# A change to a kernel

A Trainium2 kernel in raw Bass. Each change is traced through the code before it is run; then its result is given, and at the end why.

## The inputs

From the reference program:

~~~python
D_MODEL = 1024
BATCH = 1
SEQ = 2048
DEPTH = 1
DEC_BATCH = 1
DEC_SEQ = 64
PAST_LEN = 512
CHUNK = 64
Q_BLOCK = 128
MIX_WIDTH = D_MODEL
GLA_WIDTH = MIX_WIDTH // 2
GLA_HEADS = 4
GLA_DV = GLA_WIDTH // GLA_HEADS
GLA_DK = GLA_DV // 2
GLA_KEY = GLA_HEADS * GLA_DK
GATE_RANK = 16
GATE_NORM = 16.0
SB_WIDTH = MIX_WIDTH - GLA_WIDTH
SB_HEADS = 8
SB_HD = SB_WIDTH // SB_HEADS
D_FF = 4 * D_MODEL
EPS = 1e-6
SPLITS = (GLA_KEY, GLA_KEY, GLA_WIDTH, GLA_WIDTH, GATE_RANK, SB_WIDTH, SB_WIDTH, SB_WIDTH)
IN_COLS = sum(SPLITS)
SPLIT_IDX = [int(i) for i in np.cumsum(SPLITS)[:-1]]
kernel_name = 'gla_stickbreaking_hybrid_stream_step'
_drawn_inputs = setup_inputs
def setup_inputs(seed: int = 0) -> dict:
    key = jax.random.key(seed)
    ks = jax.random.split(key, 20)
    f32 = jnp.float32
    nrm = lambda k, s, sc: jax.random.normal(k, s, f32) * sc
    return {
        'x_prompt': nrm(ks[0], (BATCH, SEQ, D_MODEL), 1.0),
        'x_sample': nrm(ks[1], (DEC_BATCH, DEC_SEQ, D_MODEL), 1.0),
        'cache_sb_k': nrm(ks[2], (DEPTH, DEC_BATCH, PAST_LEN, SB_HEADS, SB_HD), 1.0),
        'cache_sb_v': nrm(ks[3], (DEPTH, DEC_BATCH, PAST_LEN, SB_HEADS, SB_HD), 1.0),
        'state_gla': nrm(ks[4], (DEPTH, DEC_BATCH, GLA_HEADS, GLA_DK, GLA_DV), 0.5),
        'norm1_g': 1.0 + nrm(ks[5], (DEPTH, D_MODEL), 0.02),
        'w_in': nrm(ks[6], (DEPTH, D_MODEL, IN_COLS), D_MODEL ** -0.5),
        'w_a2': nrm(ks[7], (DEPTH, GATE_RANK, GLA_KEY), GATE_RANK ** -0.5),
        'b_a2': nrm(ks[8], (DEPTH, GLA_KEY), 0.1),
        'q_norm_g': 1.0 + nrm(ks[9], (DEPTH, SB_HD), 0.02),
        'k_norm_g': 1.0 + nrm(ks[10], (DEPTH, SB_HD), 0.02),
        'gla_norm_g': 1.0 + nrm(ks[11], (DEPTH, GLA_DV), 0.02),
        'w_out': nrm(ks[12], (DEPTH, MIX_WIDTH, D_MODEL), MIX_WIDTH ** -0.5),
        'norm2_g': 1.0 + nrm(ks[13], (DEPTH, D_MODEL), 0.02),
        'w_up': nrm(ks[14], (DEPTH, D_MODEL, D_FF), D_MODEL ** -0.5),
        'w_down': nrm(ks[15], (DEPTH, D_FF, D_MODEL), D_FF ** -0.5),
    }
def setup_inputs(seed=0):
    import zlib
    import numpy as np
    out = dict(_drawn_inputs(seed))
    spreads = {}
    factors = {'q_norm_g': 52.858, 'gla_norm_g': 6.638, 'norm2_g': 3.265}
    for name, (base, spread) in spreads.items():
        noise = np.random.default_rng([zlib.crc32(name.encode()), seed]).standard_normal(out[name].shape)
        drawn = base * np.exp(spread * noise) if base else spread * noise
        out[name] = __import__('jax').numpy.asarray(drawn.astype(out[name].dtype))
    for name, factor in factors.items():
        out[name] = (out[name] * factor).astype(out[name].dtype)
    return out
~~~

## The kernel

This version passes the check below. Parts that the changes do not touch are left out, as marked.

~~~python
from contextlib import ExitStack
import concourse.bass as bass
from concourse import mybir
F32 = mybir.dt.float32
F32R = mybir.dt.float32r
ALU = mybir.AluOpType
ACT = mybir.ActivationFunctionType
AX = mybir.AxisListType
P = 128
D = 1024
KC = D // P
SEQ, DEC, PAST = 2048, 64, 512
TILES = SEQ // P + 1
ROWS = TILES * P
KEYS = SEQ + PAST + P
NEW_KEY_COL = SEQ + PAST
GLA_HEADS, DK, DV = 4, 64, 128
SB_HEADS, HD = 8, 64
RANK = 16
GATE_NORM = 16.0
D_FF = 4 * D
EPS = 1e-6
NEG = -(2.0 ** 100)
CHUNK = 64
LEVELS = (32, 16, 8, 4, 2, 1)
C_GQK, C_GV, C_GATE, C_ALR, C_SQ, C_SK, C_SV = 0, 512, 1024, 1536, 1552, 2064, 2576
GROUP_COLS = (C_SQ, C_SK, C_SV, C_GATE, C_GQK, C_GV)
NG = len(GROUP_COLS)
FULL_BLOCKS = 3
BT = 4
LAST_BT = TILES - FULL_BLOCKS * BT
class Pool:
    def __init__(self, nc, tag):
        self.nc, self.tag, self.ctx, self.semaphores = nc, tag, ExitStack(), []
    def __enter__(self):
        return self
    def __exit__(self, *a):
        done = self.ctx.__exit__(*a)
        if self.semaphores:
            self.nc.clear_and_free_semaphores(self.semaphores)
            self.nc.all_engine_barrier()
        return done
    def sb(self, name, shape, dt=F32):
        return self.ctx.enter_context(self.nc.sbuf_tensor(f"{self.tag}_{name}", shape, dt))
    def ps(self, name, shape, dt=F32):
        return self.ctx.enter_context(self.nc.psum_tensor(f"{self.tag}_{name}", shape, dt))
    def sem(self, name):
        self.semaphores.append(self.nc.alloc_semaphore(f"{self.tag}_{name}"))
        return self.semaphores[-1]
    def sems(self, name, n):
        return [self.sem(f"{name}{i}") for i in range(n)]
    def block(self):
        return self.ctx.enter_context(self.nc.Block())
def raw(ap):
    return ap.bitcast(F32)
def stop_at(eng, sem, value, passed):
    eng.wait_ge(sem, value)
    eng.sem_inc(passed, 1)
def bcast_rows(ap, n):
    return bass.AP(tensor=ap.tensor, offset=ap.offset, ap=[[0, P], [1, n]])
def rows(ap, t, n=1):
    return ap[bass.ds(t * P, n * P), :]
def blocks_loop(eng, body):
    with eng.Fori(0, FULL_BLOCKS) as b:
        body(b, BT, False)
    body(FULL_BLOCKS, LAST_BT, True)
def phase_project(nc, x, cache_k, norm_g, w_in, w_a2, b_a2, qg, kg, ident, qT, kT, new_k, new_v, gqk, gv, sgate, la):
    with Pool(nc, "pj") as m:
# ... lines 69 to 98 left out
        NC = PAST // P
# ... lines 100 to 121 left out
        Q_, K_, V_, GATE_, LAST_ = 0, 1, 2, 3, 5
        TX_USES = 3 * BT + 2
        BANKS, RING = 4, 2
        def slots(nt):
            return [(g, j) for g in range(NG) for j in range(nt)]
        @block.sync
        def _(sp):
# ... lines 129 to 134 left out
            def load_x(b, j):
                sp.wait_ge(s_xn, b * BT + j + 1)
                sp.dma_start(xb[:, j % 2], rows(x, b * BT + j)).then_inc(s_x[j % 2], 16)
            def load_w(b, g, first=False):
                for a in range(2):
                    if not first:
                        sp.wait_ge(s_wl, b * 2 * NG + 2 * g - 1 + a)
                    sp.dma_start(wr[:, 4 * a:4 * a + 4], w_in[a * D // 2:(a + 1) * D // 2, GROUP_COLS[g]:GROUP_COLS[g] + 512]
                                 .rearrange("(c p) n -> p c n", p=P)).then_inc(s_wr[a], 16)
# ... lines 144 to 157 left out
            def body(b, nt, last):
# ... lines 159 to 164 left out
                for n in range(len(items) + 2):
                    if n < len(items) and items[n][1] == 1:
                        g = items[n][0]
                        if g + 2 < NG:
                            load_w(b, g + 2)
                        elif not last:
                            load_w(b + 1, g + 2 - NG)
                    if n < len(items) and not last:
                        g, j = items[n]
                        if g == LAST_ - 1 and j >= BT - 2:
                            load_x(b + 1, j - (BT - 2))
                        if g == LAST_ and 1 <= j < 3:
                            load_x(b + 1, j + 1)
                    if 1 <= n <= len(items):
                        g, j = items[n - 1]
                        sample = last and j == nt - 1
                        row = b * BT + j
                        drained = b * NG * BT + n + BANKS
# ... lines 183 to 194 left out
                    if n >= 2:
                        g, j = items[n - 2]
                        if g <= K_:
                            q = g * nt + j
                            stop_at(sp, s_ev, (b * 2 * BT + q + 1) * 2 + RING, s_passed)
                            col = NEW_KEY_COL if g == K_ and last and j == nt - 1 else (b * BT + j) * P
                            sp.dma_start((qT, kT)[g][:, :, bass.ds(col, P)].rearrange("h p k -> p h k"),
                                         raw(stT[:, q % 2])).then_inc(s_sd[q % 2], 16)
# ... lines 203 to 207 left out
        def _(pool):
# ... lines 209 to 214 left out
            def inverse_rms(b, j):
                t = b * BT + j
                stop_at(pool, s_sq, t + 1, s_pass)
                pool.tensor_scalar(ssx[:, j % 2, 1:2], ssx[:, j % 2, 0:1], 1.0 / D, EPS, ALU.mult, ALU.add).then_inc(s_r1, 1)
                pool.wait_ge(s_r1, t + 1)
                pool.tensor_tensor(ssx[:, j % 2, 2:3], ssx[:, j % 2, 1:2], half_pow[:, 0:1], ALU.pow).then_inc(s_rx, 1)
# ... lines 221 to 225 left out
            def body(b, nt, last):
# ... lines 227 to 229 left out
                for n in range(len(items) + 1):
# ... lines 231 to 242 left out
                    if n >= 1:
                        g, j = items[n - 1]
                        if g <= K_:
# ... lines 246 to 255 left out
                            pool.tensor_tensor(oo, nq[:, q % 2].rearrange("p (h d) -> p h d", d=HD),
                                               g64[:, g:g + 1].to_broadcast([P, SB_HEADS, HD]), ALU.mult).then_inc(s_qg, 1)
                    if n < len(items) and items[n][0] == LAST_ and not last:
                        inverse_rms(b + 1, items[n][1])
            blocks_loop(pool, body)
        @block.scalar
        def _(act):
            act.preload_act_table_set("natural_log_exp_and_others")
            def split_w(b, g, nt):
                act.wait_ge(s_pj, b * NG * BT + ((g - 1) * nt + BT if g > 1 else g * BT))
                for a in range(2):
                    act.wait_ge(s_wr[a], 16 * (b * NG + g + 1))
                    act.activation(wh[:, g % 2, 4 * a:4 * a + 4], wr[:, 4 * a:4 * a + 4], ACT.Copy).then_inc(s_wh, 1)
            def square(b, j):
                t = b * BT + j
                act.wait_ge(s_x[j % 2], 16 * (b * BT // 2 + j // 2 + 1))
                if j >= 2:
                    act.wait_ge(s_tx, b * TX_USES + 2 * (j - 1))
                else:
                    act.wait_ge(s_tx, b * TX_USES)
                act.activation(xn[:, j % 2], xb[:, j % 2], ACT.Square, accum_out=ssx[:, j % 2, 0:1]).then_inc(s_sq, 1)
            def high_halves(b, j):
                act.wait_ge(s_pj, b * NG * BT + min(j + 1, BT))
                for a in range(2):
                    act.wait_ge(s_tx, b * TX_USES + 2 * j + a + 1)
                    act.activation(xh[:, 4 * a:4 * a + 4, j * P:(j + 1) * P],
                                   tx[:, a].rearrange("p (c k) -> p c k", k=P), ACT.Copy).then_inc(s_xh, 1)
# ... lines 283 to 304 left out
            def body(b, nt, last):
# ... lines 306 to 320 left out
                for n in range(len(items) + 2):
# ... lines 322 to 343 left out
                    if n >= 2:
                        g, j = items[n - 2]
                        if g <= K_:
# ... lines 347 to 349 left out
                            for a in range(2):
                                act.wait_ge(s_tT, 2 * c + a + 1 + RING)
                                act.activation(stT[:, q % 2, 4 * a:4 * a + 4, :],
                                               tT[:, a].rearrange("p (h k) -> p h k", k=P), ACT.Copy).then_inc(s_ev, 1)
                    if n < len(items) and items[n][1] == 0:
                        g = items[n][0]
                        if g + 1 < NG:
                            split_w(b, g + 1, nt)
                        elif not last:
                            split_w(b + 1, 0, BT)
                    if n < len(items) and not last:
                        g, j = items[n]
                        if (g, j) == (LAST_ - 1, BT - 1):
# ... lines 363 to 371 left out
        def _(dve):
# ... lines 373 to 376 left out
            def split_w(b, g):
                for a in range(2):
                    dve.wait_ge(s_wh, b * 2 * NG + 2 * g + a + 1)
                    c = slice(4 * a, 4 * a + 4)
                    dve.tensor_tensor(wl[:, g % 2, c], wr[:, c], raw(wh[:, g % 2, c]), ALU.subtract).then_inc(s_wl, 1)
            def norm(b, j):
                dve.wait_ge(s_rx, b * BT + j + 1)
                dve.scalar_tensor_tensor(out=xn[:, j % 2], in0=xb[:, j % 2], scalar=ssx[:, j % 2, 2:3], in1=gb[:],
                                         op0=ALU.mult, op1=ALU.mult).then_inc(s_xn, 1)
            def low_halves(b, j):
                for a in range(2):
                    dve.wait_ge(s_xh, 2 * (b * BT + j) + a + 1)
                    dst = xh[:, 4 * a:4 * a + 4, j * P:(j + 1) * P]
                    dve.tensor_tensor(xl[:, 4 * a:4 * a + 4, j * P:(j + 1) * P],
                                      tx[:, a].rearrange("p (c k) -> p c k", k=P), raw(dst), ALU.subtract).then_inc(s_txf, 1)
# ... lines 392 to 402 left out
            def body(b, nt, last):
# ... lines 404 to 418 left out
                for n in range(len(items) + 1):
# ... lines 420 to 451 left out
                    if n >= 1:
                        g, j = items[n - 1]
                        if g <= K_:
# ... lines 455 to 457 left out
                            dve.tensor_tensor(stk[:, q % 2, :, 1, :], src.rearrange("p (h d) -> p h d", d=HD),
                                              raw(stk[:, q % 2, :, 0, :]), ALU.subtract).then_inc(s_ql, 1)
                    if n < len(items) and items[n][1] == 0:
                        g = items[n][0]
                        if g + 1 < NG:
                            split_w(b, g + 1)
                        elif not last:
                            split_w(b + 1, 0)
                    if n < len(items) and items[n][0] == LAST_ and not last:
                        j = items[n][1]
                        norm(b + 1, j)
# ... lines 469 to 472 left out
        def _(pe):
# ... lines 474 to 477 left out
            def transposes(b, j):
                pe.wait_ge(s_xn, b * BT + j + 1 + RING)
                for a in range(2):
                    pe.wait_ge(s_txf, b * TX_USES + 2 * j + a + 1)
                    for c in range(4):
                        k = 4 * a + c
                        mm = pe.transpose(tx[:, a, c * P:(c + 1) * P], xn[:, j % 2, k * P:(k + 1) * P], idt[:])
                    mm.then_inc(s_tx, 1)
# ... lines 486 to 498 left out
            def body(b, nt, last):
                for j in range(BT - 1, nt):
                    transposes(b, j)
                half = nt * P // 2
                for a in range(2):
                    if a == 0:
                        pe.wait_ge(s_txf, b * TX_USES + 2 * nt + RING)
                    for i, (w, xx) in enumerate(((wah, xh), (wah, xl), (wal, xh))):
                        for k in range(KC):
                            mm = pe.matmul(tx[:, a, 0:half], w[:, k, :], xx[:, k, a * half:(a + 1) * half],
                                           start=(i == 0 and k == 0), stop=(i == 2 and k == KC - 1))
                    mm.then_inc(s_tx, 1)
                for j in range(nt):
                    pe.wait_ge(s_txf, b * TX_USES + 2 * nt + RING + max(2, 1 + j))
                    pe.matmul(tx[:, j % 2, 0:256], alrT[0:RANK + 1, j * P:(j + 1) * P], wa2[0:RANK + 1, :],
                              start=True, stop=True).then_inc(s_tx, 1)
                items = slots(nt)
                for n in range(len(items) + 2):
                    if n < len(items):
                        g, j = items[n]
                        if j == 0:
                            pe.wait_ge(s_wl, b * 2 * NG + 2 * g + 2)
                        pe.wait_ge(s_bank, b * NG * BT + n + 1)
                        ts = slice(j * P, (j + 1) * P)
                        for i, (xx, w) in enumerate(((xh, wh), (xh, wl), (xl, wh))):
                            for k in range(KC):
                                mm = pe.matmul(pj[:, n % 4], xx[:, k, ts], w[:, g % 2, k, :],
                                               start=(i == 0 and k == 0), stop=(i == 2 and k == KC - 1))
                        mm.then_inc(s_pj, 1)
                        if g == LAST_ and j >= 1 and not last:
                            transposes(b + 1, j - 1)
                    if n >= 2:
                        g, j = items[n - 2]
                        if g <= K_:
                            q = g * nt + j
                            c = b * 2 * BT + q
                            pe.wait_ge(s_ql, c + 1)
                            for a in range(2):
                                pe.wait_ge(s_ev, 2 * c + a + 1)
                                for h in range(4):
                                    mm = pe.transpose(tT[:, a, h * P:(h + 1) * P],
                                                      raw(stk[:, q % 2, 4 * a + h]).rearrange("p a d -> p (a d)"), idt[:])
                                mm.then_inc(s_tT, 1)
            blocks_loop(pe, body)
NL = len(LEVELS)
DCOLS = (NL + 1) * P
SCOLS = NL * CHUNK + P
def right(ap, level):
    return ap.rearrange("p (n a l) -> p n a l", a=2, l=LEVELS[level])[:, :, 1, :]
def phase_gla(nc, gqk, gv, sgate, la, gla_g, state_in, ident, sum_mats, end_mat, score_mask, mix, new_state, pad_values, load_first):
    with Pool(nc, "gl") as m:
        idt = m.sb("idt", [P, P])
        ones = m.sb("ones", [P, DCOLS + P])
        am = m.sb("am", [P, DCOLS], F32R)
        ae = m.sb("ae", [P, P], F32R)
        mask = m.sb("mask", [P, SCOLS])
        gb = m.sb("gb", [P, GLA_HEADS, DV])
        half_pow = m.sb("half_pow", [P, GLA_HEADS])
        qk = m.sb("qk", [P, 2, 512])
        lat = m.sb("lat", [P, 2, 256])
        lah = m.sb("lah", [P, 2, 256], F32R)
        lal = m.sb("lal", [P, 2, 256], F32R)
        sg = m.sb("sg", [P, 2, 512])
        v = m.sb("v", [P, 2, 512])
        qkT = m.sb("qkT", [P, 2, 4, P])
        ex = m.sb("ex", [P, 2, 2, DCOLS])
        kx = m.sb("kx", [P, 2, 2, NL, P])
        qx = m.sb("qx", [P, 2, 2, NL, P])
        qb = m.sb("qb", [P, 2, 2, 3 * P])
        ken = m.sb("ken", [P, 2, 256])
        ke = m.sb("ke", [P, 2, 256])
        sm = m.sb("sm", [P, GLA_HEADS, SCOLS])
        st = m.sb("st", [P, 2, 2, 2, DV])
        o2 = m.sb("o2", [P, 512])
        ss4 = m.sb("ss4", [P, GLA_HEADS])
        ms4 = m.sb("ms4", [P, GLA_HEADS])
        r4 = m.sb("r4", [P, GLA_HEADS])
        on = m.sb("on", [P, 512])
        sgg = m.sb("sgg", [P, 3, 512])
        mo = m.sb("mo", [P, 2, 512])
        pt = m.ps("pt", [P, 512])
        pd = m.ps("pd", [P, 2, 512])
        pn = m.ps("pn", [P, 512])
        psc = m.ps("psc", [P, 2, 512])
        po = m.ps("po", [P, 512])
        pu = m.ps("pu", [P, 512])
        names = ("c", "cs", "tr", "trq", "trk", "d", "dx", "kx", "qx", "qb", "n", "nx", "ke", "sgg",
                 "ua", "st", "sc", "sm", "lv", "as", "lh", "ll", "o", "sq", "ss", "ms", "r", "on", "mo")
        (s_c, s_cs, s_tr, s_trq, s_trk, s_d, s_dx, s_kx, s_qx, s_qb, s_n, s_nx, s_ke, s_sgg,
         s_ua, s_st, s_sc, s_sm, s_lv, s_as, s_lh, s_ll, s_o, s_sq, s_ss, s_ms, s_r, s_on, s_mo) = [m.sem(n) for n in names]
        s_in, s_v, s_md = m.sems("in", 2), m.sems("v", 2), m.sems("md", 2)
        s_pass_sp, s_pass_pe, s_pass_pool = m.sem("pass_sp"), m.sem("pass_pe"), m.sem("pass_pool")
        s_am, s_vz, s_hin, s_hv = m.sem("am"), m.sem("vz"), m.sem("hin"), m.sem("hv")
        s_si, s_so, s_sp = m.sem("si"), m.sem("so"), m.sem("sp")
        block = m.block()
        LAST = TILES - 1
        def pipeline(eng, slot):
            slot(0, 0, (1,), False)
            slot(0, 1, (1, 2), False)
            with eng.Fori(0, (LAST - 2) // 2) as i:
                slot(i + 1, 0, (3, 1, 2), False)
                slot(i + 1, 1, (3, 1, 2), False)
            slot(LAST // 2, 0, (3, 1, 2), False)
            slot(LAST // 2, 1, (3, 2), True)
            slot(LAST // 2 + 1, 0, (3,), False)
        def before(h, p, n):
            q = p - n
            h = h + q // 2
            return h, q % 2, h * 2 + q % 2
        @block.sync
        def _(sp):
            sp.dma_start(idt[:], ident).then_inc(s_c, 16)
            sp.dma_start(ones[:, 0:DCOLS], sum_mats).then_inc(s_c, 16)
            sp.dma_start(ones[:, DCOLS:DCOLS + P], end_mat).then_inc(s_c, 16)
            sp.dma_start(mask[:], score_mask).then_inc(s_c, 16)
            for h in range(GLA_HEADS):
                sp.dma_start(gb[:, h], bcast_rows(gla_g, DV)).then_inc(s_c, 16)
            def load(h, p):
                t = h * 2 + p
                for dst, src in ((qk, gqk), (lat, la), (sg, sgate)):
                    sp.dma_start(dst[:, p], rows(src, t)).then_inc(s_in[p], 16)
            load(0, 0)
            load(0, 1)
            def slot(h, p, stages, sample):
                t = h * 2 + p
                if 1 in stages:
                    if 3 in stages:
                        sp.wait_ge(s_o, 4 * (t - 1))
                    sp.dma_start(v[:, p], rows(gv, t)).then_inc(s_v[p], 16)
                if sample:
                    sp.wait_ge(s_st, 4 * LAST)
                    ns = st[:, LAST % 2, 0]
                    sp.dma_start(new_state[0].rearrange("(a b) k v -> (b k) a v", b=2), ns).then_inc(s_so, 16)
                    sp.wait_ge(s_so, 16)
                    sp.dma_start(ns, state_in.rearrange("(a b) k v -> (b k) a v", b=2)).then_inc(s_si, 16)
                if 3 in stages:
                    h2, p2, t2 = before(h, p, 2)
                    sp.wait_ge(s_mo, t2 + 1)
                    sp.dma_start(mix[bass.ds(t2 * P, P), 0:512], mo[:, p2]).then_inc(s_md[p2], 16)
                if 1 in stages and 2 in stages and not (isinstance(h, int) and h * 2 + p >= LAST):
                    sp.wait_ge(s_qb, 2 * t)
                    sp.wait_ge(s_ke, t)
                    stop_at(sp, s_sgg, t, s_pass_sp)
                    h1, p1, t1 = before(h, p, -1)
                    load(h1, p1)
            sp.wait_ge(s_vz, 1)
            load_first(sp, s_hin, s_hv)
            pipeline(sp, slot)
            sp.wait_ge(s_hin, 80)
            sp.wait_ge(s_hv, 48)
            sp.wait_ge(s_st, 4 * LAST + 2)
            sp.dma_start(new_state[1].rearrange("(a b) k v -> (b k) a v", b=2), st[:, LAST % 2, 1]).then_inc(s_so, 16)
            sp.wait_ge(s_so, 32)
            sp.wait_ge(s_md[0], 16 * (TILES // 2 + 1))
            sp.wait_ge(s_md[1], 16 * (TILES // 2))
        @block.tensor
        def _(pe):
            pe.wait_ge(s_c, 128)
            pe.wait_ge(s_am, 2)
            def stage1(h, p):
                t = h * 2 + p
                pe.wait_ge(s_in[p], 48 * (h + 1))
                pe.wait_ge(s_trq, t)
                pe.wait_ge(s_trk, t)
                for c in range(4):
                    mm = pe.transpose(pt[:, c * P:(c + 1) * P], qk[:, p, c * P:(c + 1) * P], idt[:])
                mm.then_inc(s_tr, 1)
                pe.wait_ge(s_ll, t + 1)
                for a in range(2):
                    for i, (lo, hi) in enumerate(((0, 512), (512, DCOLS))):
                        pe.wait_ge(s_dx, 4 * t + 2 * a + i - 1 if a or i else 4 * t)
                        pe.matmul(pd[:, i, 0:hi - lo], lah[:, p, a * P:(a + 1) * P], am[:, lo:hi], start=True, stop=False)
                        pe.matmul(pd[:, i, 0:hi - lo], lal[:, p, a * P:(a + 1) * P], am[:, lo:hi],
                                  start=False, stop=True).then_inc(s_d, 1)
                pe.wait_ge(s_nx, t)
                pe.matmul(pn[:, 0:256], ae[:], lah[:, p, :], start=True, stop=False)
                pe.matmul(pn[:, 0:256], ae[:], lal[:, p, :], start=False, stop=True).then_inc(s_n, 1)
            def chunk_update(p, c):
                for hd in range(GLA_HEADS):
                    a, half = hd // 2, slice(64 * (hd % 2), 64 * (hd % 2) + 64)
                    tok = slice(CHUNK * c, CHUNK * c + CHUNK)
                    mm = pe.matmul(pu[half, a * DV:(a + 1) * DV], ke[tok, p, hd * DK:(hd + 1) * DK],
                                   v[tok, p, hd * DV:(hd + 1) * DV], start=True, stop=True)
                mm.then_inc(s_ua, 1)
            def scores(h, p, t, a):
                halves = (slice(0, 64), slice(64, 128))
                pe.wait_ge(s_sm, 4 * t + 2 * a)
                for i in range(NL):
                    for e, half in enumerate(halves):
                        pe.matmul(psc[:, e, i * CHUNK:(i + 1) * CHUNK], kx[half, p, a, i, :], right(qx[half, p, a, i, :], i),
                                  start=True, stop=True)
                for e, half in enumerate(halves):
                    pe.matmul(psc[:, e, NL * CHUNK:SCOLS], qkT[half, p, 2 + a, :], qkT[half, p, a, :],
                              start=True, stop=True).then_inc(s_sc, 1)
            def outputs(h, p, t, hd):
                a, half = hd // 2, slice(64 * (hd % 2), 64 * (hd % 2) + 64)
                dst = po[:, hd * DV:(hd + 1) * DV]
                pe.wait_ge(s_as, 4 * t + hd + 1)
                pe.wait_ge(s_o, 4 * t + hd)
                pe.matmul(dst, sm[:, hd, NL * CHUNK:SCOLS], v[:, p, hd * DV:(hd + 1) * DV], start=True, stop=False)
                pe.matmul(dst, qb[half, p, a, 0:P], st[half, p, 0, a], start=False, stop=False)
                pe.matmul(dst, qb[half, p, a, P:2 * P], st[half, p, 1, a], start=False, stop=True).then_inc(s_o, 1)
            def slot(h, p, stages, sample):
                if 2 in stages:
                    h1, p1, t = before(h, p, 1)
                    pe.wait_ge(s_kx, 2 * t + 1)
                    pe.wait_ge(s_qx, 2 * t + 1)
                    scores(h1, p1, t, 0)
                    pe.wait_ge(s_v[p1], 16 * (h1 + 1))
                    pe.wait_ge(s_ke, t + 1)
                    stop_at(pe, s_st, 4 * t, s_pass_pe)
                    chunk_update(p1, 0)
                    pe.wait_ge(s_kx, 2 * t + 2)
                    pe.wait_ge(s_qx, 2 * t + 2)
                    scores(h1, p1, t, 1)
                    stop_at(pe, s_st, 4 * t + 2, s_pass_pe)
                    chunk_update(p1, 1)
                if 1 in stages:
                    stage1(h, p)
                if 2 in stages:
                    pe.wait_ge(s_on, t)
                    pe.wait_ge(s_qb, 2 * t + 2)
                    if sample:
                        pe.wait_ge(s_si, 16)
                    for hd in range(GLA_HEADS):
                        outputs(h1, p1, t, hd)
            pipeline(pe, slot)
        @block.scalar
        def _(act):
            act.preload_act_table_set("natural_log_exp_and_others")
            act.wait_ge(s_c, 128)
            act.activation(am[:], ones[:, 0:DCOLS], ACT.Copy).then_inc(s_am, 1)
            act.activation(ae[:], ones[:, DCOLS:DCOLS + P], ACT.Copy).then_inc(s_am, 1)
            def slot(h, p, stages, sample):
                if 3 in stages:
                    h2, p2, t2 = before(h, p, 2)
                    act.wait_ge(s_o, 4 * (t2 + 1))
                    act.wait_ge(s_ss, t2)
                    act.activation(o2[:], po[:], ACT.Square).then_inc(s_sq, 1)
                if 1 in stages:
                    t = h * 2 + p
                    act.wait_ge(s_tr, t + 1)
                    if 3 in stages:
                        act.wait_ge(s_o, 4 * (t - 1))
                    act.activation(qkT[:, p, 0:2], pt[:, 0:2 * P].rearrange("p (c k) -> p c k", k=P), ACT.Copy,
                                   scale=DK ** -0.5).then_inc(s_trq, 1)
                    for a in range(2):
                        for i, (lo, hi) in enumerate(((0, 512), (512, DCOLS))):
                            act.wait_ge(s_d, 4 * t + 2 * a + i + 1)
                            act.activation(ex[:, p, a, lo:hi], pd[:, i, 0:hi - lo], ACT.Exp, scale=1.0 / GATE_NORM).then_inc(s_dx, 1)
                    act.wait_ge(s_n, t + 1)
                    act.activation(ken[:, p], pn[:, 0:256], ACT.Exp, scale=1.0 / GATE_NORM).then_inc(s_nx, 1)
            pipeline(act, slot)
        @block.vector
        def _(dve):
            dve.memset(pad_values, 0.0).then_inc(s_vz, 1)
            dve.memset(st[:, 0, 0], 0.0).then_inc(s_sp, 1)
            dve.memset(qb[:], 0.0).then_inc(s_sp, 1)
            dve.wait_ge(s_sp, 2)
            dve.wait_ge(s_c, 128)
            def new_states(h, p, t, c, sample):
                dve.wait_ge(s_ua, 2 * t + c + 1)
                for a in range(2):
                    src = st[:, p, c, a]
                    dst = st[:, p, 1, a] if c == 0 else st[:, 1 - p, 0, a]
                    end = NL * P + CHUNK * c + CHUNK - 1
                    dve.scalar_tensor_tensor(out=dst, in0=src, scalar=ex[:, p, a, end:end + 1], in1=pu[:, a * DV:(a + 1) * DV],
                                             op0=ALU.mult, op1=ALU.add).then_inc(s_st, 1)
            def masked(t, hd):
                dve.wait_ge(s_sc, 4 * t + hd + 1)
                if not isinstance(t, int) or t > 0:
                    dve.wait_ge(s_o, 4 * t + hd - 3)
                dve.tensor_tensor(sm[:, hd], psc[:, hd % 2], mask[:], ALU.mult).then_inc(s_sm, 1)
            def level_sums(t, pair):
                for i in range(NL):
                    for e in range(2):
                        hd = 2 * pair + e
                        if i == 0:
                            dve.wait_ge(s_sm, 4 * t + hd + 1)
                        else:
                            dve.wait_ge(s_lv, (t * 2 + pair) * 2 * (NL - 1) + 2 * (i - 1) + e + 1)
                        whole = sm[:, hd, NL * CHUNK:SCOLS]
                        part = sm[:, hd, i * CHUNK:(i + 1) * CHUNK].rearrange("p (n l) -> p n l", l=LEVELS[i])
                        dve.tensor_tensor(right(whole, i), right(whole, i), part, ALU.add).then_inc(s_as if i == NL - 1 else s_lv, 1)
            def slot(h, p, stages, sample):
                if 2 in stages:
                    h1, p1, t = before(h, p, 1)
                    if sample:
                        dve.wait_ge(s_si, 16)
                    masked(t, 0)
                    masked(t, 1)
                    new_states(h1, p1, t, 0, sample)
# ... lines 791 to 857 left out
def attention_operands(m):
    kt = m.sb("kt", [P, 2, KEYS], F32R)
    qh = m.sb("qh", [P, 2, ROWS], F32R)
    ql = m.sb("ql", [P, 2, ROWS], F32R)
    v = m.sb("v", [P, 2, KEYS // P, HD])
    return kt, qh, ql, v
def load_head(sp, operands, h, p, qT, kT, new_v, cache_v, s_in, s_v):
    kt, qh, ql, v = operands
    def head(ap):
        return ap[bass.ds(h, 1)].rearrange("o p k -> p (o k)")
# ... lines 868 to 876 left out
def attention_units():
    units = []
    for t in range(TILES):
        lo, n = (0, t + 1) if t < TILES - 1 else (SEQ // P, PAST // P + 1)
        if n <= 8:
            units.append((t, lo, n, True, True))
        else:
            low = n // 2
            units.append((t, lo + low, n - low, True, False))
            units.append((t, lo, low, False, True))
    return units
def phase_attention(nc, operands, qT, kT, new_v, cache_v, ident, diag_mask, mix, w_out, wh, wl):
    units = [(p, *u) for p in range(2) for u in attention_units()]
    NU = len(units)
    LEAD = 4
# ... lines 892 to 894 left out
    NGR = first_group[NU]
    tiles_done = [sum(x[5] for x in units[:u]) for u in range(len(units) + 1)]
    NT = 2 * TILES
    with Pool(nc, "sb") as m:
# ... lines 899 to 919 left out
        def place(u, ring, turn=NU):
            return u % turn % ring
        def last_in(u, ring, turn=NU):
            v = u - 1
            while place(v, ring, turn) != place(u, ring, turn):
                v -= 1
            return max(v + 1, 0)
        def turns(eng, slot):
            def unit(s, last):
                return lambda k: s - k if 0 <= s - k and not (last and s - k >= NU) else None
            for s in range(LEAD):
                slot(0, s, unit(s, False))
            with eng.Fori(0, SB_HEADS // 2 - 1) as i:
                for s in range(LEAD, NU + LEAD):
                    slot(i, s, unit(s, False))
            for s in range(LEAD, NU + LEAD):
                slot(SB_HEADS // 2 - 1, s, unit(s, True))
# ... lines 937 to 940 left out
            def load(h, p):
                load_head(sp, operands, h, p, qT, kT, new_v, cache_v, s_in[p], s_v[p])
            def turn(i, last):
                for p in range(2):
                    if p == 0 or not last:
                        sp.wait_ge(s_pv, i * NGR + first_group[p * NU // 2])
                        load(2 * i + 1 + p, 1 - p)
                    sp.wait_ge(s_of, i * NT + (p + 1) * TILES)
                    sp.dma_start(mix[:, bass.ds((2 * i + p) * HD + 512, HD)].rearrange("(t p) c -> p t c", p=P),
                                 os_[:, p]).then_inc(s_os[p], 16)
# ... lines 951 to 961 left out
        def _(pool):
            for k, (n, c) in enumerate(pieces):
                pool.wait_ge(s_wr[k % 2], 16 * (k // 2 + 1))
                pool.tensor_copy(wh[:, n, c:c + 2], wr[:, k % 2]).then_inc(s_wh, 1)
                pool.wait_ge(s_wh, k + 1)
                pool.tensor_tensor(wl[:, n, c:c + 2], wr[:, k % 2], raw(wh[:, n, c:c + 2]), ALU.subtract).then_inc(s_wl, 1)
        @block.tensor
        def _(pe):
            pe.wait_ge(s_cr, 2)
            def logits(i, u):
# ... lines 972 to 976 left out
                for b in range((n + 3) // 4):
                    nb = min(4, n - 4 * b)
                    dst = z[:, u % 2, 512 * b:512 * b + nb * P]
                    keys = kt[:, p, (lo + 4 * b) * P:(lo + 4 * b + nb) * P]
                    masked = first and 4 * b + nb == n
                    pe.matmul(dst, qh[:, p, t * P:(t + 1) * P], keys, start=True, stop=False)
                    mm = pe.matmul(dst, ql[:, p, t * P:(t + 1) * P], keys, start=False, stop=not masked)
# ... lines 984 to 986 left out
            def transposes(i, u, j):
                if j < len(groups[u]):
                    g4, nb = groups[u][j]
                    gi = first_group[u] + j
                    pe.wait_ge(s_w, i * NU + u + 1)
                    pe.wait_ge(s_wt, i * NGR + max(gi - 1, 0))
                    for c in range(nb):
                        mm = pe.transpose(tp[:, gi % 2, c * P:(c + 1) * P], w[:, u % 2, (4 * g4 + c) * P:(4 * g4 + c + 1) * P], idt[:])
                    mm.then_inc(s_tr, 1)
            def values(i, u):
# ... lines 997 to 1003 left out
                for j, (g4, nb) in enumerate(groups[u]):
                    gi = first_group[u] + j
                    pe.wait_ge(s_wt, i * NGR + gi + 1)
                    for c in range(nb):
                        key = lo + 4 * g4 + c
                        mm = pe.matmul(po[:, tt % 2, 0:HD], wt[:, place(gi, 4, NGR), c * P:(c + 1) * P], v[:, p, key],
                                       start=(first and j == 0 and c == 0), stop=(last and 4 * g4 + c == n - 1))
                    mm.then_inc(s_pv, 1)
            def slot(i, s, u):
                if u(2) is not None:
                    transposes(i, u(2), 0)
                if u(2) is not None:
                    transposes(i, u(2), 1)
                if u(-1) is not None:
                    logits(i, u(-1))
                if u(3) is not None:
                    values(i, u(3))
# ... lines 1021 to 1028 left out
            def absolute(i, u):
                act.wait_ge(s_z, i * NU + u + 1)
                act.wait_ge(s_sc, i * NU + last_in(u, 3))
                n = units[u][3] * P
                act.activation(a[:, place(u, 3), 0:n], z[:, u % 2, 0:n], ACT.Abs).then_inc(s_ab, 1)
            def weights(i, u):
                act.wait_ge(s_sc, i * NU + u + 1)
                act.wait_ge(s_tr, i * NGR + first_group[max(u - 1, 0)])
                n = units[u][3] * P
                act.activation(w[:, u % 2, 0:n], g[:, u % 2, 0:n], ACT.Exp, scale=-1.0).then_inc(s_w, 1)
            def exponential(i, u):
                act.wait_ge(s_ab, i * NU + u + 1)
                n = units[u][3] * P
                act.activation(a[:, place(u, 3), 0:n], a[:, place(u, 3), 0:n], ACT.Exp, scale=-1.0).then_inc(s_ex, 1)
            def logarithm(i, u):
                act.wait_ge(s_ex, i * NU + u + 1)
                n = units[u][3] * P
                act.activation(a[:, place(u, 3), 0:n], a[:, place(u, 3), 0:n], ACT.Ln, bias=1.0).then_inc(s_ln, 1)
            def slot(i, s, u):
                if u(0) is not None:
                    exponential(i, u(0))
                    logarithm(i, u(0))
                if u(1) is not None:
                    weights(i, u(1))
                if u(-1) is not None:
                    absolute(i, u(-1))
# ... lines 1055 to 1073 left out
            def scan(i, u):
                n = units[u][3] * P
                dve.wait_ge(s_sp, i * NU + u + 1)
                dve.wait_ge(s_gt, i * NU + u + 1)
                ins = dve.tensor_tensor_scan(g[:, u % 2, n - 2::-1], z[:, u % 2, n - 1:0:-1], a[:, place(u, 3), n - 2::-1],
                                             g[:, u % 2, n - 1:n], ALU.add, ALU.subtract)
                if followed[u]:
                    ins.then_inc(s_ss, 1)
                    dve.wait_ge(s_ss, i * nf[NU] + nf[u] + 1)
                    ins = dve.tensor_tensor(ssum[:], g[:, u % 2, 0:1], z[:, u % 2, 0:1], ALU.add)
                ins.then_inc(s_sc, 1)
            def transposed(i, u, j):
                if j < len(groups[u]):
                    nb = groups[u][j][1]
                    gi = first_group[u] + j
                    dve.wait_ge(s_tr, i * NGR + gi + 1)
                    dve.wait_ge(s_pv, i * NGR + last_in(gi, 4, NGR))
                    dve.tensor_copy(wt[:, place(gi, 4, NGR), 0:nb * P], tp[:, gi % 2, 0:nb * P]).then_inc(s_wt, 1)
            def output(i, u):
                p, t, lo, n, first, last = units[u]
                if last:
                    tt = tiles_done[u]
                    dve.wait_ge(s_pv, i * NGR + first_group[u + 1])
                    if tt % TILES == 0:
                        dve.wait_ge(s_os[p], 16 * (i + u // NU))
                    dve.tensor_copy(os_[:, p, t, :], po[:, tt % 2, 0:HD]).then_inc(s_of, 1)
            def slot(i, s, u):
                if u(4) is not None:
                    output(i, u(4))
                if u(2) is not None:
                    transposed(i, u(2), 0)
                if u(0) is not None:
                    negated_softplus(i, u(0))
                if u(2) is not None:
                    transposed(i, u(2), 1)
                if u(0) is not None:
                    scan(i, u(0))
            turns(dve, slot)
def phase_output(nc, mix, x, wh, wl, norm_g, ident, h_out, hTh, hTl):
    with Pool(nc, "ot") as m:
# ... lines 1114 to 1133 left out
        def pipeline(eng, slot):
            slot(0, 0, "A")
            slot(0, 1, "AB")
            with eng.Fori(0, (TILES - 3) // 2) as i:
                slot(i + 1, 0, "ABC")
                slot(i + 1, 1, "ABC")
            slot((TILES - 1) // 2, 0, "ABC")
            slot((TILES - 1) // 2, 1, "BC")
            slot((TILES + 1) // 2, 0, "C")
        def before(k, p, n):
            q = p - n
            k = k + q // 2
            return k, q % 2, k * 2 + q % 2
        @block.sync
        def _(sp):
# ... lines 1149 to 1154 left out
            def slot(k, p, stages):
                t = k * 2 + p
                if "A" in stages and "B" in stages and not (isinstance(k, int) and t == TILES - 1):
                    _, p1, t1 = before(k, p, -1)
                    sp.wait_ge(s_a, t)
                    sp.dma_start(mi[:, p1], rows(mix, t1)).then_inc(s_m[p1], 16)
                if "B" in stages:
                    _, p1, t1 = before(k, p, 1)
                    sp.wait_ge(s_h, t1 + 1)
                    sp.dma_start(rows(h_out, t1), hb[:, p1]).then_inc(s_ho[p1], 16)
                    if "A" in stages and not (isinstance(k, int) and t == TILES - 1):
                        _, p2, t2 = before(k, p, -1)
                        sp.dma_start(xb[:, p2], rows(x, t2)).then_inc(s_x[p2], 16)
# ... lines 1168 to 1178 left out
        def _(pe):
            pe.wait_ge(s_c, 32)
            def slot(k, p, stages):
# ... lines 1182 to 1188 left out
                if "B" in stages:
                    k1, p1, t = before(k, p, 1)
                    pe.wait_ge(s_ml, t + 1)
                    if not isinstance(t, int) or t >= 2:
                        pe.wait_ge(s_h, t - 1)
                    for n in range(2):
                        for i, (mm_, ww) in enumerate(((mh, wh), (mh, wl), (ml, wh))):
                            for c in range(KC):
                                mm = pe.matmul(pp[:, p1, n * 512:(n + 1) * 512], mm_[:, p1, c], ww[:, n, c],
                                               start=(i == 0 and c == 0), stop=(i == 2 and c == KC - 1))
                    mm.then_inc(s_b, 1)
                if "C" in stages:
# ... lines 1201 to 1208 left out
        def _(act):
            act.preload_act_table_set("natural_log_exp_and_others")
            def slot(k, p, stages):
# ... lines 1212 to 1222 left out
                if "B" in stages:
                    k1, p1, t = before(k, p, 1)
                    act.wait_ge(s_h, t + 1)
                    if not isinstance(t, int) or t >= 2:
                        act.wait_ge(s_t, t - 1)
                    act.activation(hn[:, p1], hb[:, p1], ACT.Square, accum_out=ss[:, p1, 0:1]).then_inc(s_sq, 1)
# ... lines 1229 to 1252 left out
        def _(pool):
            pool.memset(half_pow[:], -0.5).then_inc(s_cs, 1)
            pool.wait_ge(s_cs, 1)
            def slot(k, p, stages):
                if "B" in stages:
                    k1, p1, t = before(k, p, 1)
                    stop_at(pool, s_sq, t + 1, s_pass_pool)
                    pool.tensor_scalar(ss[:, p1, 1:2], ss[:, p1, 0:1], 1.0 / D, EPS, ALU.mult, ALU.add).then_inc(s_ms, 1)
                    pool.wait_ge(s_ms, t + 1)
                    pool.tensor_tensor(ss[:, p1, 2:3], ss[:, p1, 1:2], half_pow[:], ALU.pow).then_inc(s_r, 1)
            pipeline(pool, slot)
FG = 256
FC = FG // P
NFG = D_FF // FG
def phase_mlp(nc, hTh, hTl, h, w_up, w_down, y):
    NB = FULL_BLOCKS + 1
    nts = [BT] * FULL_BLOCKS + [LAST_BT]
    tokens = [BT * P] * FULL_BLOCKS + [BT * P + DEC]
    W = LAST_BT * P
    with Pool(nc, "ml") as m:
# ... lines 1273 to 1292 left out
        CRED = LAST_BT
        def steps(eng, step, enter=lambda b: None, leave=lambda b: None):
            for b in range(NB):
                enter(b)
                with eng.Fori(0, NFG // 2 - 2) as i:
                    step(b, 2 * i, 0)
                    step(b, 2 * i + 1, 1)
                for g in range(NFG - 4, NFG):
                    step(b, g, g % 2)
                leave(b)
        def ahead(b, g, n):
            if isinstance(g, int):
                b, g = b + (g + n) // NFG, (g + n) % NFG
                return (b, g) if b < NB else None
            return b, g + n
        def number(b, g):
            return g + b * NFG
        def tile_no(b, g, j):
            return g * nts[b] + (b * NFG * BT + j)
        @block.sync
        def _(sp):
            def load_up(b, g):
                sp.wait_ge(s_ul, number(b, g))
                sp.dma_start(ur[:], w_up[:, bass.ds(g * FG, FG)].rearrange("(c p) n -> p c n", p=P)).then_inc(s_ur, 16)
            def load_down(b, g):
                sp.wait_ge(s_dl, number(b, g))
                sp.dma_start(dr[:], w_down[bass.ds(g * FG, FG), :].rearrange("(c p) n -> p c n", p=P)).then_inc(s_dr, 16)
            def load_rows(b):
                n = tokens[b]
                for dst, src, sem in ((xh, hTh, s_hx), (xl, hTl, s_lx)):
                    sp.dma_start(raw(dst[:, b % 2, :, 0:n]), src[:, :, b * BT * P:b * BT * P + n].rearrange("c k t -> k c t")).then_inc(sem[b % 2], 16)
            def load_y(b, j):
                sp.dma_start(ya[:, j], rows(h, b * BT + j)).then_inc(s_y[j], 16)
# ... lines 1326 to 1333 left out
            def enter(b):
                if b + 1 < NB:
                    sp.wait_ge(s_up, b * NFG * FC)
                    load_rows(b + 1)
            def step(b, g, p):
                n = ahead(b, g, 3)
                if n:
                    load_up(*n)
                n = ahead(b, g, 2)
                if n:
                    load_down(*n)
            def leave(b):
                for j in range(nts[b]):
                    t = b * BT + j
                    sp.wait_ge(s_ya, tile_no(b, NFG - 1, j) + 1 + CRED)
                    n = DEC if t == TILES - 1 else P
                    sp.dma_start(y[t * P:t * P + n, :], ya[0:n, j]).then_inc(s_yo[j], 16)
                if b + 1 < NB:
                    for j in range(nts[b + 1]):
                        if j < nts[b]:
                            sp.wait_ge(s_yo[j], 16 * (b + 1))
                        load_y(b + 1, j)
# ... lines 1356 to 1359 left out
        def _(pe):
            def up(b, g, p):
                G = number(b, g)
# ... lines 1363 to 1366 left out
                for f in range(FC):
                    for i, (w, xx) in enumerate(((uh, xh), (uh, xl), (ul, xh))):
                        for c in range(KC):
                            if isinstance(g, int) and g == 0 and f == 0 and i == 1 and c == 0:
                                pe.wait_ge(s_lx[b % 2], 16 * (b // 2 + 1))
                            for bank, at, size in cuts:
                                mm = pe.matmul(pu[:, f, bank, 0:size], w[:, p, c, f * P:(f + 1) * P], xx[:, b % 2, c, at:at + size],
                                               start=(i == 0 and c == 0), stop=(i == 2 and c == KC - 1))
                    mm.then_inc(s_up, 1)
            def down(b, g, p):
                G = number(b, g)
                pe.wait_ge(s_dl, G + 1)
                pe.wait_ge(s_tl, (G + 1) * FC)
                for j in range(nts[b]):
                    pe.wait_ge(s_ya, tile_no(b, g, j) - 1 + CRED)
                    q = (p * nts[b] + j) % 2
                    for n in range(2):
                        for i, (tt, w) in enumerate(((th, dh), (th, dl), (tl, dh))):
                            for f in range(FC):
                                mm = pe.matmul(pd[:, q, n * 512:(n + 1) * 512], tt[:, p, f, j * P:(j + 1) * P],
                                               w[:, p, f, n * 512:(n + 1) * 512],
                                               start=(i == 0 and f == 0), stop=(i == 2 and f == FC - 1))
                    mm.then_inc(s_dn, 1)
            pe.wait_ge(s_hx[0], 16)
            up(0, 0, 0)
            pe.wait_ge(s_pad, 2)
            def step(b, g, p):
                n = ahead(b, g, 1)
                if n:
                    if n[0] != b:
                        pe.wait_ge(s_hx[n[0] % 2], 16 * (n[0] // 2 + 1))
                    up(*n, 1 - p)
                down(b, g, p)
            steps(pe, step)
        @block.scalar
        def _(act):
            act.preload_act_table_set("natural_log_exp_and_others")
            def split_up(b, g, p):
                G = number(b, g)
                act.wait_ge(s_ur, (G + 1) * 16)
                if not (isinstance(g, int) and b == 0 and g < 2):
                    act.wait_ge(s_up, (G - 1) * FC)
                act.activation(uh[:, p], ur[:], ACT.Copy).then_inc(s_uh, 1)
            def split_down(b, g, p):
                G = number(b, g)
                act.wait_ge(s_dr, (G + 1) * 16)
                if not (isinstance(g, int) and b == 0 and g == 0):
                    before_last(act, b, g)
                act.activation(dh[:, p], dr[:], ACT.Copy).then_inc(s_dh, 1)
            def before_last(eng, b, g):
                if isinstance(g, int) and g < 1:
                    eng.wait_ge(s_dn, tile_no(b - 1, NFG - 1, 0))
                else:
                    eng.wait_ge(s_dn, tile_no(b, g - 1, 0))
            def hidden(b, g, p):
                G = number(b, g)
# ... lines 1423 to 1429 left out
                for f in range(FC):
                    act.wait_ge(s_r, G * FC + f + 1)
                    if not (isinstance(g, int) and b == 0 and g < 2):
                        if f == 0:
                            before_last(act, b, g)
# ... lines 1435 to 1439 left out
            def step(b, g, p):
                n = ahead(b, g, 2)
                if n:
                    split_up(*n, p)
                n = ahead(b, g, 1)
                if n:
                    split_down(*n, 1 - p)
                    hidden(*n, 1 - p)
            steps(act, step)
        @block.gpsimd
        def _(pool):
            def split_up(b, g, p):
                pool.wait_ge(s_uh, number(b, g) + 1)
                pool.tensor_tensor(ul[:, p], ur[:], raw(uh[:, p]), ALU.subtract).then_inc(s_ul, 1)
            pool.wait_ge(s_ul0, 1)
            pool.sem_inc(s_ul, 1)
            split_up(0, 1, 1)
            def step(b, g, p):
                n = ahead(b, g, 2)
                if n:
                    split_up(*n, p)
            steps(pool, step)
        @block.vector
        def _(dve):
# ... lines 1464 to 1468 left out
            def split_down(b, g, p):
                dve.wait_ge(s_dh, number(b, g) + 1)
                dve.tensor_tensor(dl[:, p], dr[:], raw(dh[:, p]), ALU.subtract).then_inc(s_dl, 1)
            def hidden(b, g, p):
                G = number(b, g)
                n = tokens[b]
                for f in range(FC):
                    dve.wait_ge(s_th, G * FC + f + 1)
                    dve.tensor_tensor(r[:, f, 0:n], r[:, f, 0:n], r[:, f, 0:n], ALU.mult).then_inc(s_sq, 1)
                for f in range(FC):
                    dve.wait_ge(s_sq, G * FC + f + 1)
                    dve.tensor_tensor(tl[:, p, f, 0:n], r[:, f, 0:n], raw(th[:, p, f, 0:n]), ALU.subtract).then_inc(s_tl, 1)
            def add(b, g, p):
                for j in range(nts[b]):
                    k = tile_no(b, g, j)
                    dve.wait_ge(s_dn, k + 1)
                    dve.wait_ge(s_y[j], 16 * (b + 1) if j < BT else 16)
                    dve.wait_ge(s_ya, k - nts[b] + 1 + CRED)
                    q = (p * nts[b] + j) % 2
                    dve.tensor_tensor(ya[:, j], ya[:, j], pd[:, q], ALU.add).then_inc(s_ya, 1)
            split_down(0, 0, 0)
            hidden(0, 0, 0)
            def step(b, g, p):
                n = ahead(b, g, 1)
                if n:
                    split_down(*n, 1 - p)
                    hidden(*n, 1 - p)
                add(b, g, p)
# ... lines 1497 to 1512 left out
def layer(nc, x, ck, cv, state_in, norm1, w_in, w_a2, b_a2, qg, kg, gla_g, w_out, norm2, w_up, w_down,
          ident, diag_mask, sum_mats, end_mat, score_mask, y, new_k, new_v, new_state):
    def scratch(name, *shape):
        return nc.dram_tensor(name, shape, F32, kind="Internal").ap()
# ... lines 1517 to 1533 left out
def kernel(**inputs):
# ... lines 1535 to 1551 left out
    args = [nc.dram_tensor(name, a.shape, _mybir.dt.from_np(a.dtype), kind="ExternalInput").ap() for name, a in arrays.items()]
    outs = {"y": (SEQ + DEC, D), "new_k": (SEQ + DEC, 512), "new_v": (SEQ + DEC, 512), "new_state": (2, GLA_HEADS, DK, DV)}
    for name, shape in outs.items():
        args.append(nc.dram_tensor(f"out_{name}", shape, F32, kind="ExternalOutput").ap())
# ... lines 1556 to 1558 left out
    def heads(a):
        return a.reshape(1, 1, -1, SB_HEADS, HD)
# ... lines 1561 to 1563 left out
~~~

## The check

Each version is built for the chip and then run in the instruction-level simulator with its race detector on. The run must end, and the outputs must be finite and agree with the reference within bounds. A version can fail by a data race, a semaphore race, a deadlock, NaN or inf, wrong values, a read of memory that it has not written, or a refusal by the build. The simulator fills memory that was never written with NaN and refuses most reads of bytes that still belong to an earlier tile.

## Change 1, to the kernel above

~~~diff
--- before.py
+++ after.py
@@ -641,8 +641,9 @@
                     stop_at(sp, s_sgg, t, s_pass_sp)
                     h1, p1, t1 = before(h, p, -1)
                     load(h1, p1)
-            sp.wait_ge(s_vz, 1)
-            load_first(sp, s_hin, s_hv)
+                if isinstance(h, int) and h * 2 + p == LAST - 1:
+                    sp.wait_ge(s_vz, 1)
+                    load_first(sp, s_hin, s_hv)
             pipeline(sp, slot)
             sp.wait_ge(s_hin, 80)
             sp.wait_ge(s_hv, 48)
~~~

### Trace

1. The diff has one hunk, on the sync queue of `phase_gla`.
   - Removed: `sp.wait_ge(s_vz, 1)` and `load_first(sp, s_hin, s_hv)`, which stood before `pipeline(sp, slot)`.
   - Added: the same two calls at the end of sync's `slot`, under `if isinstance(h, int) and h * 2 + p == LAST - 1:`.
   - Touched: semaphores `s_vz`, `s_hin`, `s_hv`, and the buffers that `load_first` fills. No shape, bank or pool tag changes.

2. Constants. `TILES = SEQ // P + 1` = 2048/128 + 1 = 17. In `phase_gla`, `LAST = TILES - 1` = 16. The new guard therefore asks for h*2+p == 15 with h a Python int.

3. Which calls of `slot` does `pipeline` make?
   - `slot(0, 0, (1,), False)`: h int, value 0.
   - `slot(0, 1, (1, 2), False)`: h int, value 1.
   - `with eng.Fori(0, (LAST - 2) // 2) as i:` gives 7 trips, i = 0..6. The body calls `slot(i + 1, 0, ...)` and `slot(i + 1, 1, ...)`, values 2,3 on the first trip, 8,9 on the trip i = 3, and 14,15 on the last trip.
   - `slot(LAST // 2, 0, (3, 1, 2), False)`: h = 8, value 16.
   - `slot(LAST // 2, 1, (3, 2), True)`: h = 8, value 17.
   - `slot(LAST // 2 + 1, 0, (3,), False)`: h = 9, value 18.

   The int calls cover 0, 1, 16, 17, 18. Value 15 arises only inside the loop, at i = 6, p = 1.

4. Is h a Python int inside the loop? `Fori` is used as a context manager, so Python runs its body once, and `i` stands for a runtime counter. The code already depends on this: `not (isinstance(h, int) and h * 2 + p >= LAST)` separates the peeled slots, and `masked` has `not isinstance(t, int) or t > 0`. So `i + 1` is an expression, `isinstance(h, int)` is False, and the guard short-circuits for both calls in the body. Even if the counter were a plain int with one value, a body run once could emit 15 only for that single value, 6, while the loop starts at 0.

5. Consequence at build: across the seven traced calls of sync's `slot` the guard is False each time. Neither the `s_vz` wait nor the `load_first` call is ever emitted. The printed text holds no other call of `load_first` in `phase_gla`.

6. Who waits for it? After `pipeline(sp, slot)` sync still has `sp.wait_ge(s_hin, 80)` and `sp.wait_ge(s_hv, 48)`. Those need 80/16 = 5 and 48/16 = 3 DMA completions, which is the semaphore pair passed to `load_first`. Both semaphores come fresh from `m.sem("hin")` and `m.sem("hv")`, and no printed instruction other than the dropped DMAs increments them. Lines 791 to 857, the body of `load_head` and the `load_first` argument built in `layer` are left out; those unseen lines are not guessed at. With nothing printed raising it, `s_hin` stays at 0 and the wait for 80 cannot be met.

7. Does sync reach that wait, or stop earlier for another reason? The removed `s_vz` wait only followed `dve.memset(pad_values, 0.0).then_inc(s_vz, 1)`, and no later pipeline instruction on sync needs it. The slots' waits on `s_o`, `s_mo`, `s_qb`, `s_ke`, `s_sgg`, `s_st` and the loads into `v`, `qk`, `lat`, `sg` are unchanged. The pipeline therefore runs through value 18 as before, with the last `mix` store issued, and sync halts at `s_hin`.

8. Could stale or unwritten operands be met first? Attention would read `kt`, `qh`, `ql`, `v` for the first head, which nothing loaded. That phase follows the `phase_gla` pool: the block has to finish, and `__exit__` then clears semaphores and runs `all_engine_barrier()`. Sync's stream never finishes its block, so those reads are not reached. The unwritten operands are a second fault that sits behind the hang.

9. Races: the dropped DMAs remove accesses and add none, so no new unordered pair appears on `pad_values` or the operand buffers. The remaining increments and waits are untouched.

10. Weighing. The certain fault on every schedule is a guard that no traced call satisfies, followed by an unconditional wait for 80 on a semaphore left at 0. The forecast is that the sync engine waits for ever at `sp.wait_ge(s_hin, 80)`, reported as a deadlock, before any unloaded operand can be read.

Verdict before the run: it deadlocks (chance of passing: 2 in 100).

### Result

The version deadlocked.

~~~text
DeadlockException: Deadlock detected!
simulate(): machine quiescent with 5 timeline(s) still parked — deadlock:
  The program has branches, so an instruction said to be still to come may never run.
  Core 0: SP is stuck at I-4250 (EventSemaphore, just before kernel.py:651): gl_hin (Sem140) is 0 and must be >= 80. Nothing found on this core adds to it under that name.
  Core 0: PL is stuck at I-5672 (EventSemaphore, just before kernel.py:40): barrier_Pool_Activation_PE_DVE_SP_gather (Sem96) is 3 and must be >= 4. SP I-5669 (Drain, just after kernel.py:651) would add 1, but comes 4 instructions after I-4250, where SP is stuck; 28 more instructions would add to it.
  Core 0: ACT is stuck at I-5664 (EventSemaphore, just after kernel.py:738): barrier_Pool_Activation_PE_DVE_SP_release (Sem97) is 0 and must be >= 1. PL I-5673 (EventSemaphore, just before kernel.py:40) would add 4, but comes 1 instruction after I-5672, where PL is stuck; 7 more instructions would add to it.
  Core 0: DVE is stuck at I-5668 (EventSemaphore, just after kernel.py:805): barrier_Pool_Activation_PE_DVE_SP_release (Sem97) is 0 and must be >= 1. PL I-5673 (EventSemaphore, just before kernel.py:40) would add 4, but comes 1 instruction after I-5672, where PL is stuck; 7 more instructions would add to it.
  Core 0: PE is stuck at I-5666 (EventSemaphore, just after kernel.py:701): barrier_Pool_Activation_PE_DVE_SP_release (Sem97) is 0 and must be >= 1. PL I-5673 (EventSemaphore, just before kernel.py:40) would add 4, but comes 1 instruction after I-5672, where PL is stuck; 7 more instructions would add to it.
~~~

## Trying a fix

Steps 3 to 6 found it: `gl_hin`, 0 against 80 just before SP's line 651, is the `s_hin` of step 6; the other four engines only wait at the closing barrier. The guard must name a peeled slot; `LAST`, 16, is the first one after 15.

~~~diff
--- before.py
+++ after.py
@@ -642,5 +642,5 @@
                     h1, p1, t1 = before(h, p, -1)
                     load(h1, p1)
-                if isinstance(h, int) and h * 2 + p == LAST - 1:
+                if isinstance(h, int) and h * 2 + p == LAST:
                     sp.wait_ge(s_vz, 1)
                     load_first(sp, s_hin, s_hv)
~~~

`slot(LAST // 2, 0, (3, 1, 2), False)` has h = 8 and p = 0, so the guard holds exactly once, outside the loop. The `s_vz` wait and the loads are emitted once, before the waits for 80 and 48. The memset that raises `s_vz` is DVE's first instruction, so no cycle arises. The remaining risk is likely small: the left-out body of `load_first` might depend on its earlier place. Chance of passing: 94 in 100.

The patched version passed the check.

The run confirms that the guard with `LAST` lets sync emit the loads and finish; the patched version was not run on a chip. It cures the fault and adds no wait beyond those of the change. It gives up one slot: the loads follow slot 16 in place of slot 15, which the change named.

## Why change 1 failed

The rule, from the code and the message, is that a wait for a count above what the semaphore holds needs emitted increments that reach it: a Python `if` in a body that is traced once decides whether an instruction exists at all, not on which trip it runs. Before the change `load_first` stood unconditionally ahead of `pipeline(sp, slot)`, so its increments were always emitted. A chip would hang too: by the Trainium skill's page on debugging hangs, an unsatisfiable semaphore wait is a usual cause of a kernel hang (not run).

The trace in hindsight. The forecast was right. Steps 3 to 6 decided it, and their numbers hold when recounted: 7 trips of the loop, and seven traced calls, two before the loop, two in its body and three after it.

Step 6 left open whether left-out lines raise `s_hin`; the message reports that nothing was found that does. The second fault, operands left unloaded (step 8), is absent from the patched version, where `load_first` is emitted.

To carry over. When a one-time action moves under a guard that tests for a Python int index, list the peeled calls and their values: an index reached only inside a `Fori` body, where it is built from a runtime counter, never satisfies the guard, and a later wait that needs the action's increments then hangs.
